# A change to a kernel

A Trainium2 kernel in raw Bass. Each change is traced through the code before it is run; then its result is given, and at the end why.

## The inputs

From the reference program:

~~~python
D_MODEL = 1024
BATCH = 1
SEQ = 512
DEPTH = 1
HEAD_DIM = 64
N_SB = 4
N_MOBA = 4
N_FOX = 4
N_DSA = 4
BRANCH_W = 4 * HEAD_DIM
N_BRANCH = 4
Q_BLOCK = 128
MOBA_BLOCK = 256
MOBA_TOPK = 3
MOBA_Q_CHUNK = 32
DSA_TOPK = 256
IDX_HEADS = 8
IDX_DIM = 32
T5_BUCKETS = 32
T5_MAX_DIST = 128
D_FF = 2816
CONV_W = 3
RMS_EPS = 1e-6
NEG_BIG = -1e30
IN_SIZES = (
    [BRANCH_W] * 3
    + [BRANCH_W] * 3
    + [BRANCH_W] * 3 + [N_FOX]
    + [BRANCH_W, HEAD_DIM, HEAD_DIM]
    + [IDX_HEADS * IDX_DIM, IDX_DIM, IDX_HEADS]
)
P_IN = int(sum(IN_SIZES))
IN_SPLITS = tuple(int(v) for v in np.cumsum(IN_SIZES)[:-1])
DEPTH_2 = 2
MIX_WIDTH = D_MODEL
N_GROUPS = 4
GROUP_WIDTH = MIX_WIDTH // N_GROUPS
EPS = 1e-6
ROPE_THETA = 10000.0
MLA_HEADS = 4
MLA_NOPE = 64
MLA_ROPE = 32
MLA_V = GROUP_WIDTH // MLA_HEADS
MLA_Q_LORA = 256
MLA_KV_LORA = 128
ATTN_BLOCK = 128
SG_HEADS = 4
SG_CHUNK = 128
SG_HALF = GROUP_WIDTH
HG_HEADS = 4
HG_KEY = 128
HG_VAL = GROUP_WIDTH // HG_HEADS
RET_QK = 64
def setup_inputs(seed=0):
    out = dict(first_inputs(seed))
    for name, value in second_inputs(seed + 1).items():
        if name != "x":
            out[name + "_2"] = value
    return out
def setup_inputs(seed=0):
    import zlib
    import numpy as np
    out = dict(_drawn_inputs(seed))
    spreads = {}
    factors = {}
    for name, (base, spread) in spreads.items():
        noise = np.random.default_rng([zlib.crc32(name.encode()), seed]).standard_normal(out[name].shape)
        drawn = base * np.exp(spread * noise) if base else spread * noise
        out[name] = __import__('jax').numpy.asarray(drawn.astype(out[name].dtype))
    for name, factor in factors.items():
        out[name] = (out[name] * factor).astype(out[name].dtype)
    return out
~~~

## The kernel

This version passes the check below. Parts that the changes do not touch are left out, as marked.

~~~python
import itertools
from contextlib import ExitStack
import numpy as np
import concourse.bass as bass
from concourse import mybir
F32 = mybir.dt.float32
F32R = mybir.dt.float32r
U8 = mybir.dt.uint8
I32 = mybir.dt.int32
ACT = mybir.ActivationFunctionType
ALU = mybir.AluOpType
AX = mybir.AxisListType
P = 128
S = 512
TT = S // P
# ... lines 16 to 18 left out
FC = FF // P
HD = 64
NH = 4
# ... lines 22 to 36 left out
              fxf=2304, dsq=2308, dsk=2564, dsv=2628, ixq=2692, ixk=2948, ixw=2980)
B_COLS = dict(cq=0, ckv=256, zu=416, zv=672, hq=928, hf=1440, hi=1952, hg=2208,
# ... lines 39 to 45 stand in the diff
A_NROWS = 32 + 2 * FC
L_ROWS = dict(ffn1=0, mix=8, q=16, kv=18, sg=19, lb=21, hg=25, ret=27, ffn2=29, ple=37)
# ... lines 48 to 122 left out
    key = [np.exp((P - 1 - p).astype(f32) * g) for g in lg]
# ... lines 124 to 143 left out
    def up(self, *what):
        self.n += self.unit
        if what:
            self.same(*what)
        return self.sem, self.unit
    def same(self, *what):
        assert what not in self.book.marks, what
        self.book.marks[what] = (self.name, self.n)
class Engine(Count):
    def at(self, *what):
        known = self.book.known
        if known is None:
            return self.sem, 1
        name, n = known.marks[what]
        return self.book.sems[name], n
    def last(self):
        return self.sem, self.n
def program(nc, x, out, k, scratch, book):
# ... lines 162 to 185 left out
    sb("between", [P, 48])
# ... lines 187 to 191 left out
    def C(name, rows=slice(0, P)):
        a, n = CONST_AT[name]
        return const[rows, a:a + n]
    spot = [0]
    def area(n, at=None):
# ... lines 197 to 236 left out
    def operand(at, n=DC):
        return chunks(ar[:, at:at + n * S], n)
    yh, yl = operand(0), operand(4096)
    mh, ml = operand(9216), operand(13312)
# ... lines 241 to 267 left out
    zu, zv = chunks(area(1024)), area(1024).rearrange("p (i d) -> p i d", i=TT)
# ... lines 269 to 285 left out
    hn = chunks(area(1024))
    hT = chunks(area(1024))
    gnt = chunks(area(1024))
# ... lines 289 to 291 left out
    sgw = area(512, scratch_at + 2184 + 1024).rearrange("p (h s) -> p h s", h=NH)
    sgwT = area(512).rearrange("p (h s) -> p h s", h=NH)
    sgb = area(P)
    sgbb = chunks(area(256))
# ... lines 296 to 310 left out
    bank = [ctx.enter_context(nc.psum_tensor(f"bank{i}", [P, S], F32)) for i in range(8)]
    SC, PT, OB = bank[4:6], bank[6], bank[7]
# ... lines 313 to 317 left out
    T = Engine(book, book.sems["tensor_done"], "tensor_done")
    V = Engine(book, book.sems["vector_done"], "vector_done")
    A = Engine(book, book.sems["scalar_done"], "scalar_done")
    Q = Engine(book, book.sems["stores"], "stores")
# ... lines 322 to 327 left out
    Q.unit = 16
    pair_of = {}
    done_at = {}
    block = ctx.enter_context(nc.Block())
    ident = C("ident")
    @block.sync
    def _(sp):
        def load(dst, src, *what):
            sp.dma_start(dst, src).then_inc(*loads.up(*what))
        def rowload(dst, src, n):
            load(dst[0:n, :], src.rearrange("(c q) -> c q", q=P))
        def piece(*parts):
            s = load_at.n % 2
            for dst, src in parts:
                if load_at.n >= 2:
                    sp.wait_ge(split, 2 * load_at.n - 2)
                sp.dma_start(dst(raw[:, s, :]), src).then_inc(landed[s], 16)
# ... lines 345 to 358 left out
        def slab(w, c0):
            whole(w, c0)
            whole(w, c0 + P)
# ... lines 362 to 365 left out
        sp.dma_start(xraw, x.rearrange("(i p) d -> p i d", p=P)).then_inc(*first_loads.up())
        sp.dma_start(const[:, :], k["const"]).then_inc(*first_loads.up("x"))
# ... lines 368 to 401 left out
        def ffn(w_gate, w_up, w_down, between=None):
# ... lines 403 to 417 left out
        up = k["w_up"][0]
        ffn(up[:, 0:FF], up[:, FF:2 * FF], k["w_down"][0])
        for l in range(LAYERS):
# ... lines 421 to 425 left out
            def tables(n):
                if n == 2:
                    sp.wait_ge(*Q.at("added", "c", DC - 1))
                    load(pos_i.bitcast(I32), k["positions_2"].to_broadcast([P, S]), "pos")
                if n == 8:
                    sp.wait_ge(*Q.at("pos_in"))
# ... lines 432 to 439 left out
            whole(w, B_COLS["ckv"] + HD)
            slab(w, B_COLS["hi"])
            slab(w, B_COLS["hq"] + 256)
            for name in ("rq", "rv", "rk"):
                slab(w, B_COLS[name])
            two_rows(at_layer("mla_w_uq"), 0, 0, NH * MLA_D)
            ukv = at_layer("mla_w_ukv").rearrange("p (h c) -> p h c", h=NH)
            def keys_or_values(i):
                return (lambda slot: slot[:, 256 * i:256 * i + 256].rearrange("p (h c) -> p h c", h=NH),
                        ukv[:, :, i * HD:i * HD + HD])
            piece(keys_or_values(0), keys_or_values(1))
            for name in ("zu", "zv"):
                slab(w, B_COLS[name])
            sp.wait_ge(*Q.at("hn", 1, l))
            load(sgw, at_layer("sg_w_s").rearrange("(h t) s -> t h s", h=NH))
            load(sgb[0:NH, :], at_layer("sg_b_s"), "sg", l)
            for name in ("rg", "hg"):
                slab(w, B_COLS[name])
            proj("lout", at_layer("w_out"))
            def ple_input(n):
                if n == FC + 8:
                    sp.wait_ge(*Q.at("hidden", f"g{l}", FC - 1))
# ... lines 462 to 464 left out
            for j in range(4):
                slab(pg, j * 256)
# ... lines 467 to 469 left out
        for i in range(TT):
            sp.wait_ge(*Q.at("out_ready", i))
            sp.dma_start(rows[:, i, :], outrow[:, i, :]).then_inc(*Q.up("stored", i))
        sp.wait_ge(*Q.last())
# ... lines 474 to 487 left out
    def _(pe):
        slabs = {}
        turn = [0]
        def slab_start(key, wide=False, ring=2):
            s = (turn[0] + 1) % (3 if wide else ring)
            turn[0] = s
            if s in slabs:
                pe.wait_ge(*T.at("evac", *slabs[s]))
            slabs[s] = key
            pair_of[key] = s
            return s
# ... lines 499 to 518 left out
        def gemm_fm(key, rhs, ready=None, order=range(DC), wide=False):
# ... lines 520 to 541 left out
        def gemm_half(key, rhs, b, wide=False):
# ... lines 543 to 561 left out
        def both_slots_fm(key, rhs):
# ... lines 563 to 567 left out
            ins.then_inc(*T.up("gemm", *key))
# ... lines 569 to 580 left out
        now = [0]
        def grains_fm(key, rhs, ring=2):
# ... lines 583 to 599 left out
        def grains_tm(key, rhs, ring=2):
# ... lines 601 to 625 left out
                yield "end" if tiles[0] else None
# ... lines 627 to 639 left out
        def attention(tag, score, value, mode, between=None, begun=None, behind=None):
            def scores(u):
                hh, i = u // TT, u % TT
                if u >= 2:
                    pe.wait_ge(*T.at("score_used", tag, u - 2))
                score(SC[u % 2], hh, i).then_inc(*T.up("score", tag, u))
            scores(0)
            scores(1)
            if begun:
                begun()
            for u in range(NH * TT):
                hh, i = u // TT, u % TT
                pe.wait_ge(*T.at("prob", tag, u))
                if u >= 1:
                    pe.wait_ge(*T.at("probT", tag, u - 1))
                p = (prob if mode == 1 else lprob)[:, u % 2, :]
                pt = (probT if mode == 1 else lprobT)[:, u % 2, :]
                for j in range(i + 1):
                    ins = pe.transpose(PT[:, j * P:j * P + P], p[:, j * P:j * P + P], ident)
                ins.then_inc(*T.up("turned", tag, u))
                if u + 2 < NH * TT:
                    scores(u + 2)
                if between:
                    between(u)
                pe.wait_ge(*T.at("probT", tag, u))
                r = hh % 2 * HD
                for j in range(i + 1):
                    ins = pe.matmul(OB[r:r + HD, i * P:i * P + P], value(hh, j), pt[:, j * P:j * P + P],
                                    start=(j == 0), stop=(j == i))
                ins.then_inc(*T.up("pv", tag, u))
                if behind:
                    behind(u)
# ... lines 672 to 778 left out
        def branch(key, rhs2, wide=False):
# ... lines 780 to 819 left out
        def ffn(tag, rhs, after, far, between=lambda q, kk: None):
# ... lines 821 to 827 left out
            for q in range(4):
                s = slab_start((tag, "d", q), True)
                for kk in range(FC // 2):
# ... lines 831 to 843 left out
                    def second(b):
                        for i in range(2):
                            end = kk == FC // 2 - 1 and i == 1
# ... lines 847 to 873 left out
        for l in range(LAYERS):
# ... lines 875 to 888 left out
            def rotations(key, first, n, ready):
                s = slab_start(key)
                pe.wait_ge(*T.at("evac", *ready))
# ... lines 892 to 894 left out
                ins.then_inc(*T.up("gemm", *key))
                done_at[key] = now[0]
                yield "end"
            def latent_queries(j):
# ... lines 899 to 908 left out
                else:
                    ins.then_inc(*T.up("gemm", "uq", j, l))
# ... lines 911 to 913 left out
            def latent_keys():
# ... lines 915 to 918 left out
                ins.then_inc(*T.up("gemm", "uk", l))
                done_at["uk", l] = now[0]
                yield "end"
            def latent_values():
                s = slab_start(("uv", l))
                ins = token_major(s, kv_in, piece_cols(256, 512, 256))
                piece_used(ins, "gemm", "uv", l)
# ... lines 926 to 949 stand in the diff
                done_at["sgm", l] = now[0]
                yield "end"
            stream = itertools.chain(
                grains_tm(("hi", l), xk), rotations(("rot", 2, l), NH, 1, ("ckv", l)), grains_fm(("hq", 1, l), xk),
                grains_fm(("rq", l), xk), grains_tm(("rv", l), xk), grains_fm(("rk", l), xk),
# ... lines 955 to 961 stand in the diff
                while due[0] > 0 and stop[0] != now[0]:
                    due[0] -= 1
                    if next(stream, None) == "end":
                        stop[0] = now[0]
# ... lines 966 to 1000 left out
            def recurrence_out(hh):
                r = hh % 2 * HD
                where = {(1, 0): 0, (2, 1): 1, (3, 2): 2, (2, 0): 3, (3, 1): 4, (3, 0): 5}
                if hh == 0:
                    pe.wait_ge(*T.at("evac", "hi", l))
                    pe.wait_ge(*T.at("ms_read", f"kv{l}"))
                if hh == 2:
                    pe.wait_ge(*T.at("gin", "h", 0, l))
# ... lines 1009 to 1017 left out
                ins.then_inc(*T.up("hg_pv", hh, l))
            def mean_square(tag, c, psum, src):
                pe.wait_ge(*T.at("gsq", tag, c, l))
                pe.matmul(psum[:, :], C("group"), src, start=True, stop=True).then_inc(*T.up("gms", tag, c, l))
# ... lines 1022 to 1038 left out
            def recurrence_ends():
# ... lines 1040 to 1042 left out
                mean_square("h", 1, OB, gnt[:, 0, :])
            def ret_swaps(n0):
                for n in (n0, n0 + 1):
                    src = (rq, rk)[n // 2][:, n % 2, :]
                    if n >= 2:
                        pe.wait_ge(*T.at("ret_rot", n - 2, l))
                    pe.matmul(bank[2 + n % 2][:, :], C("swap"), src, start=True, stop=True)\
                        .then_inc(*T.up("ret_swap", n, l))
# ... lines 1051 to 1056 stand in the diff
                return slice(i * P, i * P + P)
            def ret_turn():
                for c in range(2):
                    pe.wait_ge(*T.at("ret_rot", 2 + c, l))
                    for j in range(TT - 1):
                        ins = pe.transpose(bank[2 + c][:, chunk(j)], rk[:, c, chunk(j)], ident)
                    ins.then_inc(*T.up("ret_turned", c, l))
            def ret_states():
                pe.wait_ge(*T.at("ret_keys", l))
                for hh in range(NH):
                    r = hh % 2 * HD
                    for j in range(TT - 1):
                        a = (hh // 2 * 3 + j) * HD
                        ins = pe.matmul(bank[2][r:r + HD, a:a + HD], gnr[hh // 2][:, j * P + r:j * P + r + HD],
# ... lines 1071 to 1076 stand in the diff
                    ins = pe.matmul(bank[3][:, chunk(i)], heads(rk, hh)[:, chunk(i)], heads(rq, hh)[:, chunk(i)],
                                    start=True, stop=True)
                ins.then_inc(*T.up("ret_score", hh, l))
# ... lines 1080 to 1086 stand in the diff
                for i in range(TT):
                    ins = pe.matmul(bank[2][r:r + HD, chunk(i)], rv[:, i, hh * HD:hh * HD + HD], rw[:, hh % 2, chunk(i)],
# ... lines 1089 to 1091 left out
                                        rqd[r:r + HD, hh // 2, chunk(i)], start=False, stop=True)
                ins.then_inc(*T.up("ret_pv", hh, l))
# ... lines 1094 to 1117 stand in the diff
                    ret_out(2)
                    ret_out(3)
# ... lines 1120 to 1132 stand in the diff
                if (q, kk) in ((2, 5), (3, 7)):
                    c = q - 2
# ... lines 1135 to 1137 left out
                    for i in range(TT):
                        ins = pe.transpose(OB[:, i * P:i * P + P], pin[:, i, c * P:c * P + P], ident)
# ... lines 1140 to 1165 left out
    def _(act):
        def copy_pair(key, dst, scale=1.0, f=ACT.Copy):
            s = evac_start(key)
            for b in range(2):
                ins = act.activation(dst[b], bank[2 * s + b][:, :], f, scale=scale)
                ins.then_inc(*A.up(*(("evac", *key) if b == 1 else ())))
        def evac_start(key):
            act.wait_ge(*A.at("gemm", *key))
            return pair_of[key]
        def copy_tm(key, dst, f=ACT.Copy):
            copy_pair(key, [dst[:, 2 * b:2 * b + 2, :].rearrange("p i d -> p (i d)") for b in range(2)], f=f)
        def first_parts(tag, src, dst, ready="xn"):
            for i, a in enumerate(src):
                if ready:
                    act.wait_ge(*A.at(*((ready, i) if ready == "mixed" else (ready, tag, i))))
                act.activation(dst[:, i, :], a, ACT.Copy).then_inc(*A.up("xh", tag, i))
        def normed_input(tag, after, c, gain, dst, first_gain=None):
            act.wait_ge(*A.at("added", after, c))
            act.activation(dst[:, c, :], h[:, c, :], ACT.Copy, scale=gain[:, c:c + 1]).then_inc(*A.up("xh", tag, c))
# ... lines 1185 to 1206 left out
        hk8 = [h[:, i, :] for i in range(DC)]
# ... lines 1208 to 1214 stand in the diff
                if u >= 2:
                    act.wait_ge(*A.at("turned", tag, u - 2))
# ... lines 1217 to 1222 stand in the diff
                n = (u % TT + 1) * P
                act.wait_ge(*A.at("turned", tag, u))
                act.activation(lprobT[:, u % 2, 0:n], PT[:, 0:n], ACT.Copy).then_inc(*A.up("probT", tag, u))
                if between:
                    between(u)
                if u % (2 * TT) == 2 * TT - 1:
                    c = u // (2 * TT)
                    act.wait_ge(*A.at("pv", tag, u))
                    act.activation(cq[:, c, :], OB[:, :], ACT.Copy).then_inc(*A.up("o", tag, c))
        def attentions(tags, between):
# ... lines 1233 to 1241 left out
            for v in range(len(tags) * m):
# ... lines 1243 to 1247 left out
                act.activation(probT[:, u % 2, 0:n], PT[:, 0:n], ACT.Copy).then_inc(*A.up("probT", tag, u))
# ... lines 1249 to 1251 left out
        def out_half(tag, u, b):
            c = u // (2 * TT)
            act.wait_ge(*A.at("pv", tag, u))
            if b and c == 0:
                act.wait_ge(*A.at("branch_split", b - 1))
                if b >= 2:
                    act.wait_ge(*A.at("evac", "branch", b - 2, DC // 2 - 1))
            act.activation(attn[:, c, :], OB[:, :], ACT.Copy).then_inc(*A.up("o", tag, c))
            act.wait_ge(*A.last())
            act.activation(op_hi[:, b % 2 * 2 + c, :], attn[:, c, :], ACT.Copy).then_inc(*A.up("branch_first", b, c))
        def gate_on(b, g, dst):
            s = evac_start(("gate", b, g))
            if b < 3 and 4 * b + g >= 2:
                act.wait_ge(*A.at("evac", "branch", *divmod(4 * b + g - 2, DC // 2)))
            for c in range(2):
                act.activation(dst[:, c, :], bank[2 * s + c][:, :], other_table(ACT.Sigmoid))\
                    .then_inc(*A.up(*(("evac", "gate", b, g) if c else ())))
        def decay_table(hh):
            s = evac_start(("fxt", hh))
            act.wait_ge(*A.at("score_used", "mb", 4 * hh + 3))
            act.activation(bias[:, hh, :], bank[2 * s][:, :], ACT.Copy).then_inc(*A.up("evac", "fxt", hh))
        def latent_keys_in():
            s = evac_start(("dsf",))
            for a in range(2):
                act.activation(dsk[a * HD:a * HD + HD, :], bank[2 * s][0:HD, :], ACT.Copy).then_inc(*A.up())
            for a in range(4):
                act.activation(ixk[32 * a:32 * a + 32, :], bank[2 * s + 1][0:32, :], ACT.Copy).then_inc(*A.up())
            act.activation(zlog[0:NH, 0:S], bank[2 * s + 1][HD:HD + NH, :], ACT.Copy).then_inc(*A.up("evac", "dsf"))
        def latent_values_in():
            s = evac_start(("dst",))
            for b in range(2):
                src = bank[2 * s + b][:, :].rearrange("p (i d) -> p i d", i=2)
                dst = dsv[:, 2 * b:2 * b + 2, :]
                act.activation(dst[:, :, 0:HD], src[:, :, HD:P], ACT.Copy).then_inc(*A.up())
                act.activation(dst[:, :, HD:], src[:, :, P + 32:P + 40], ACT.Copy)\
                    .then_inc(*A.up(*(("evac", "dst") if b else ())))
        def stick_breaking():
# ... lines 1289 to 1301 left out
            for u in range(NH * TT):
# ... lines 1303 to 1308 left out
                act.activation(probT[:, u % 2, 0:n], PT[:, 0:n], ACT.Copy).then_inc(*A.up("probT", "sb", u))
# ... lines 1310 to 1315 left out
        for c in range(DC):
            act.wait_ge(*A.at("x_turned", c))
            act.activation(h[:, c, :], SC[c % 2][:, :], ACT.Copy).then_inc(*A.up("x_in", c))
        act.wait_ge(*A.at("cols_turned"))
        n = LAYERS * L_NROWS
        act.activation(pcol[:, 0:A_NROWS], PT[:, 0:A_NROWS], ACT.Copy).then_inc(*A.up())
        act.activation(convw.rearrange("p j c -> p (j c)"), PT[:, 128:128 + 6 * FC], ACT.Copy).then_inc(*A.up())
        act.activation(lcol[:, :], PT[:, 264:264 + n], ACT.Copy).then_inc(*A.up("cols_in"))
# ... lines 1324 to 1328 left out
        act.activation(t5_rev[0:8, 0:512], OB[0:8, :], ACT.Copy).then_inc(*A.up("t5_kept"))
# ... lines 1330 to 1341 left out
        for i in range(8):
            act.wait_ge(*A.at("flip", i))
            act.activation(bias[:, i, :], SC[i % 2][:, :], ACT.Copy).then_inc(*A.up("bias", i))
# ... lines 1345 to 1372 left out
        def ffn(tag, after, far, between=lambda n: None):
# ... lines 1374 to 1407 left out
        for l in range(LAYERS):
# ... lines 1409 to 1412 left out
            def sigmoids(j):
                act.wait_ge(*A.at("evac", "hf", j, l))
# ... lines 1415 to 1432 left out
            def rows_in(name, dst, f=ACT.Copy):
                s = evac_start((name, l))
                for i in range(TT):
                    act.activation(dst[:, i, :], bank[2 * s + i // 2][:, i % 2 * 256:i % 2 * 256 + 256], f,
                                   scale=rcol[:, i:i + 1]).then_inc(*A.up(*(("evac", name, l) if i == TT - 1 else ())))
            def level_copy(n):
# ... lines 1439 to 1443 left out
                if lv == 0 and hh >= 2:
                    act.wait_ge(*A.at("hg_pv", hh - 2, l))
# ... lines 1446 to 1449 left out
            def latent_in(n):
                for j in range(2):
                    if done_at["uq", j, l] == n:
                        s = evac_start(("uq", j, l))
                        act.wait_ge(*A.at("lvl", 3 * UNIT_LEVELS - 1, l))
                        for b in range(2):
                            ins = act.activation(qh[2 * j + b][0:MLA_D, :], bank[2 * s + b][0:MLA_D, :], ACT.Copy,
                                                 scale=MLA_D ** -0.5)
                            ins.then_inc(*A.up(*(("evac", "uq", j, l) if b else ())))
                if done_at["uk", l] == n:
                    s = evac_start(("uk", l))
                    for hh in range(NH):
                        ins = act.activation(kh[hh][0:HD, :], bank[2 * s + hh // 2][hh % 2 * HD:hh % 2 * HD + HD, :],
                                             ACT.Copy)
                        ins.then_inc(*A.up(*(("evac", "uk", l) if hh == 3 else ())))
                if done_at["uv", l] == n:
                    copy_pair(("uv", l), [a.rearrange("p i d -> p (i d)") for a in mv])
            def group_square(tag, c, dst, src):
                act.activation(dst, src, ACT.Square).then_inc(*A.up("gsq", tag, c, l))
# ... lines 1469 to 1473 left out
            act.activation(rcol[:, :], PT[:, 0:TT], ACT.Copy).then_inc(*A.up("rcol_in", l))
# ... lines 1475 to 1492 left out
            for n in range(UNITS):
# ... lines 1494 to 1498 left out
                if lv in (2, 4):
                    act.wait_ge(*A.at("off", hh, lv // 4, l))
                    if lv == 2 and hh:
                        act.wait_ge(*A.at("hg_pv", hh - 1, l))
                    a, b = (0, 512) if lv == 2 else (512, 768)
                    act.activation(off[:, a:b], PT[:, 0:b - a], ACT.Copy).then_inc(*A.up("offs", hh, lv // 4, l))
# ... lines 1505 to 1508 left out
                if n == 2:
                    act.wait_ge(*A.at("evac", "ckv", l))
                    for i, t in enumerate((gnt[:, 1, :], qtmp)):
                        act.activation(t, cq[:, i, :], ACT.Square).then_inc(*A.up("sq", f"q{l}", i))
                    act.activation(gnt[:, 0, :], ckv, ACT.Square).then_inc(*A.up("sq", f"kv{l}", 0))
# ... lines 1514 to 1526 left out
                if (hh, lv) == (2, 3):
                    act.wait_ge(*A.at("hg_pv", 1, l))
                    act.activation(hn[:, 0, :], OB[:, :], ACT.Copy).then_inc(*A.up("gin", "h", 0, l))
                    act.wait_ge(*A.last())
                    group_square("h", 0, gnt[:, 0, :], hn[:, 0, :])
# ... lines 1532 to 1541 stand in the diff
                    act.activation(dst[:, c, :], dst[:, c, :], f).then_inc(*A.up(*((name, l) if c else ())))
            def lout_first(i):
                src = (cq, zu, hgate, rgate)[i // 2][:, i % 2, :]
                act.activation(lout_operand(i)[0], src, ACT.Copy).then_inc(*A.up("xh", f"lout{l}", i))
            def between(u):
                if u == 0:
                    root(OB[:, :], "gms", "h", 1, l)
# ... lines 1549 to 1561 left out
                if u in (6, 10):
                    act.wait_ge(*A.at("ret_pv", 1 if u == 6 else 3, l))
                    act.activation(gnr[0], bank[2][:, :], ACT.Copy).then_inc(*A.up("gin", "r", u // 10, l))
# ... lines 1565 to 1574 left out
                for name, dst in (("rg", rgate), ("hg", hgate)):
                    if done_at[name, l] == LATENT + u - 1:
# ... lines 1577 to 1592 stand in the diff
                normed_input(f"f2{l}", f"lout{l}", c, lgain(l, "ffn2"), yh)
            ffn(f"g{l}", f"f2{l}", True)
            for c in range(DC):
                if c == 6:
                    act.wait_ge(*A.at("early_used", f"g{l}"))
                    for n in range(2):
                        act.wait_ge(*A.at("p_turned", l, n))
                        act.activation(op_hi[:, n, :], OB[:, :], ACT.Copy).then_inc(*A.up("p_first", l, n))
# ... lines 1601 to 1607 left out
            for j in range(4):
                act.wait_ge(*A.at("evac", "gate", f"p{l}", j))
# ... lines 1610 to 1640 left out
    def _(v):
        def evac_start(key):
            v.wait_ge(*V.at("gemm", *key))
            return pair_of[key]
        def last():
            v.wait_ge(*V.last())
        def tt(out, a, b, op, *what):
            v.tensor_tensor(out, a, b, op).then_inc(*V.up(*what))
# ... lines 1649 to 1684 left out
        def norm(tag, src, dst, g, first=None, second=None):
            rstd(SC[0][:, :], (tag,))
            for i in range(len(src) + 1):
                if i < len(src):
                    stt(dst[i], src[i], g[:, i:i + 1], nrm[:, 1, :], ALU.mult, ALU.mult, "xn", tag, i)
                if i and first is not None:
# ... lines 1691 to 1697 stand in the diff
                last()
                v.tensor_reduce(stat[:, u % 2, 0:1], SC[u % 2][:, 0:n], AX.X, ALU.max).then_inc(*V.up())
                last()
                ts(stat[:, u % 2, 1:2], stat[:, u % 2, 0:1], -1.0, None, ALU.mult, None, "negmax", tag, u)
            def shares(u):
                n = (u % TT + 1) * P
                v.wait_ge(*V.at("score_used", tag, u))
                v.reciprocal(stat[:, u % 2, 3:4], stat[:, u % 2, 2:3]).then_inc(*V.up())
                last()
                ts(lprob[:, u % 2, 0:n], lprob[:, u % 2, 0:n], stat[:, u % 2, 3:4], None, ALU.mult, None,
                   "prob", tag, u)
# ... lines 1709 to 1714 stand in the diff
                    shares(u + 1)
                between(u)
        def attentions(runs, between):
            m = NH * TT
            def peak(w):
# ... lines 1720 to 1728 left out
                if tag == "fx" and i == 0:
                    v.wait_ge(*V.at("evac", "fxt", hh))
# ... lines 1731 to 1760 left out
        def gate_branch(b, g, gate, tmp):
            s = evac_start(("branch", b, g))
            v.wait_ge(*V.at("evac", "gate", b, g))
# ... lines 1764 to 1814 left out
        for u in range(NH * TT):
            n = (u % TT + 1) * P
            sp, pr, z = soft[:, u % 2, 0:n], prob[:, u % 2, 0:n], SC[u % 2][:, 0:n]
# ... lines 1818 to 1823 left out
            v.tensor_tensor_scan(pr[:, ::-1], sp[:, ::-1], sp[:, ::-1], 0.0, ALU.add, ALU.bypass).then_inc(*V.up())
# ... lines 1825 to 1830 left out
        v.wait_ge(*V.at("evac", "dst"))
# ... lines 1832 to 1934 left out
        def gated(tag, after, far, between=lambda n: None):
# ... lines 1936 to 2023 left out
        for l in range(LAYERS):
# ... lines 2025 to 2102 left out
            def masked(n):
                hh, lv, _ = place(n)
                v.wait_ge(*V.at("lvl", n, l))
                if lv == 3:
                    v.wait_ge(*V.at("lvl_used", n - 1, l))
                if lv == 3 and hh >= 2:
                    v.wait_ge(*V.at("hg_pv", hh - 2, l))
                last()
                v.memset(stat[:, 0, 3:4], 0.0).then_inc(*V.up())
                m = levels[:, lv * P:lv * P + P][:, None, :].to_broadcast([P, TT, P])
                v.copy_predicated(scT[:, hh % 2, :].rearrange("p (i t) -> p i t", i=TT), m,
                                  SC[n % 2][:, :].rearrange("p (i t) -> p i t", i=TT)).then_inc(*V.up("lvl_used", n, l))
            def rotated(n):
                for j in range(3):
                    if done_at["rot", j, l] == n:
                        s = evac_start(("rot", j, l))
                        for i in range(1 if j == 2 else 2):
                            x0 = kpe if j == 2 else qh[2 * j + i][64:96, :]
                            t0 = qtmp[64:96, :]
                            last()
                            tt(t0, bank[2 * s + i][64:96, :], rope[64:96, 3, :], ALU.mult)
                            tt(x0, x0, rope[64:96, 2, :], ALU.mult)
                            last()
                            tt(x0, x0, t0, ALU.add)
                        V.same("evac", "rot", j, l)
            def recurrence_normed(c):
                rstd_last(("h", c, l))
                stt(hn[:, c, :], hn[:, c, :], g("hg")[:, c:c + 1], nrm[:, 1, :], ALU.mult, ALU.mult, "hn", c, l)
# ... lines 2131 to 2139 left out
            for n in range(UNITS):
# ... lines 2141 to 2151 left out
                if n == 1:
                    s = evac_start(("ckv", l))
                    tt(ckv, bank[2 * s][:, :], hrstd, ALU.mult)
# ... lines 2155 to 2161 stand in the diff
                if lv == 3 and hh < NH - 1:
                    tail(hh + 1)
                if lv == 5 and hh < NH - 1:
                    carried(hh + 1)
                if n == 5:
                    rstd_first(OB[:, :], (f"q{l}",))
# ... lines 2168 to 2177 left out
                if n == 15:
                    rstd_last((f"kv{l}",), None, hn[:, 1, :], gnt[:, 1, :])
                    stt(ckv, ckv, g("kv")[:, 0:1], hn[:, 1, :], ALU.mult, ALU.mult, "xn", f"kv{l}", 0)
                if n == 17:
                    rest(f"kv{l}", 0, ckv, op_hi[:, 2, :], op_lo[:, 2, :])
                if done_at["hq", 1, l] == n - 1:
                    rows_out(("hq", 1, l), hq[:, 2:4, :])
                if done_at["rq", l] == n - 1:
# ... lines 2186 to 2192 stand in the diff
                    recurrence_normed(0)
# ... lines 2194 to 2201 stand in the diff
                    t0 = rw[:, n % 2, :]
                    v.wait_ge(*V.at("ret_swap", n, l))
# ... lines 2204 to 2219 left out
            def gated_group(c):
                rstd(bank[3][:, :], ("r", c, l))
                stt(gnr[1], bank[2][:, :], g("ret")[:, c:c + 1], nrm[:, 1, :], ALU.mult, ALU.mult)
                last()
                v.wait_ge(*V.at("rg", l))
                tt(rgate[:, c, :], rgate[:, c, :], gnr[1], ALU.mult, "gout", "r", c, l)
            def between(u):
                for name, dst in (("zu", zu), ("rg", rgate), ("hg", hgate)):
# ... lines 2228 to 2239 stand in the diff
                    for c in range(2):
                        y = sgy[:, c, :]
                        last()
                        stt(y.rearrange("p (i t) -> p i t", i=TT),
                            bank[2 * s + c][:, :].rearrange("p (i t) -> p i t", i=TT),
                            g("sg")[:, c:c + 1], sgbb[:, c:c + 1, :].to_broadcast([P, TT, P]), ALU.mult, ALU.add)
                    V.same("evac", "sgm", l)
                    last()
                    for c in range(2):
# ... lines 2249 to 2260 stand in the diff
                        tt(rqd[:, c, :].rearrange("p (i t) -> p i t", i=TT),
# ... lines 2262 to 2268 stand in the diff
                    for j in (1, 2):
                        last()
                        for c in range(2):
                            stt(ret_state[:, c, j, :], ret_state[:, c, j - 1, :], R("chunk", c, 1), sums_of[:, c, j, :],
# ... lines 2273 to 2284 stand in the diff
                    layer_norm(2 * u - 11)
                if u == 10:
# ... lines 2287 to 2295 left out
                    last()
# ... lines 2297 to 2315 stand in the diff
            def ple_in(q):
                if q == 3:
                    for n in range(2):
                        v.wait_ge(*V.at("p_first", l, n))
                        tt(op_lo[:, n, :], OB[:, :], op_hi[:, n, :].bitcast(F32), ALU.subtract, "p_split", l, n)
# ... lines 2321 to 2382 left out
~~~

## The check

Each version is built for the chip and then run in the instruction-level simulator with its race detector on. The run must end, and the outputs must be finite and agree with the reference within bounds. A version can fail by a data race, a semaphore race, a deadlock, NaN or inf, wrong values, a read of memory that it has not written, or a refusal by the build. The simulator fills memory that was never written with NaN and refuses most reads of bytes that still belong to an earlier tile.

## Change 1, to the kernel above

~~~diff
--- before.py
+++ after.py
@@ -39,7 +39,7 @@
               rq=2464, rk=2720, rv=2976, rg=3232)
 SB_BEHIND = ("mbq", "mbk", "mbv", "dsq", "ix", "dst", "fxq", "fxk")
 ROUNDS = [(2 * u, 2 * u + 1) for u in range(16)] + [(32 + u,) for u in range(16)]
-LOUT_ORDER = (6, 0, 4, 5, 2, 3, 7, 1)
+LOUT_ORDER = (6, 0, 7, 4, 5, 2, 3, 1)
 UNITS = NH * UNIT_LEVELS
 LATENT = 100
 A_ROWS = dict(mix=0, ffn=8, fin1=16, fin2=24, conv_b=32)
@@ -926,24 +926,23 @@
                 done_at["uv", l] = now[0]
                 yield "end"
             def spatial_weights():
-                s = slab_start(("sgw", l), False, 1)
                 pe.wait_ge(*T.at("sg", l))
                 for i in range(NH):
-                    pe.transpose(bank[2 * s][:, i * P:i * P + P], sgw[:, i, :], ident)
+                    ins = pe.transpose(bank[3][:, i * P:i * P + P], sgw[:, i, :], ident)
+                ins.then_inc(*T.up("sgw_turned", l))
+            def spatial_biases():
+                pe.wait_ge(*T.at("ret_prefix", l))
                 hs = C("headsel", slice(0, NH)).rearrange("p (c q) -> p c q", c=2)
                 for c in range(2):
-                    ins = pe.matmul(bank[2 * s + 1][:, c * P:c * P + P], hs[:, c, :], sgb[0:NH, :], start=True,
-                                    stop=True)
-                ins.then_inc(*T.up("gemm", "sgw", l))
-                done_at["sgw", l] = now[0]
-                yield "end"
+                    ins = pe.matmul(bank[2][:, c * P:c * P + P], hs[:, c, :], sgb[0:NH, :], start=True, stop=True)
+                ins.then_inc(*T.up("sgb_spread", l))
             def spatial_mix():
                 s = slab_start(("sgm", l), False, 1)
                 pe.wait_ge(*T.at("zv_normed", l))
                 for c in range(2):
-                    for hh in (2 * c, 2 * c + 1):
-                        r = hh % 2 * HD
-                        for i in range(TT):
+                    for i in range(TT):
+                        for hh in (2 * c, 2 * c + 1):
+                            r = hh % 2 * HD
                             ins = pe.matmul(bank[2 * s + c][r:r + HD, i * P:i * P + P],
                                             zv[:, i, hh * HD:hh * HD + HD], sgwT[:, hh, :], start=True, stop=True)
                 ins.then_inc(*T.up("gemm", "sgm", l))
@@ -955,7 +954,7 @@
                 latent_queries(0), latent_queries(1), latent_keys(), rotations(("rot", 0, l), 0, 2, ("uq", 0, l)),
                 rotations(("rot", 1, l), 2, 2, ("uq", 1, l)), latent_values(), grains_fm(("zu", l), xk, 1),
                 grains_tm(("zv", l), xk, 1), grains_fm(("rg", l), xk, 1), grains_fm(("hg", l), xk, 1),
-                spatial_weights(), spatial_mix())
+                spatial_mix())
             stop, due = [None], [0]
             def fill(n):
                 due[0] += n
@@ -1051,6 +1050,8 @@
             def score_mla(o, hh, i):
                 if hh == 0 and i < 2:
                     pe.wait_ge(*T.at("lvl_used", UNITS - 2 + i, l))
+                if hh == 2 and i == 0:
+                    pe.wait_ge(*T.at("evac", "rot", 1, l))
                 qk(o, qh[hh][0:MLA_D, :], kh[hh][0:MLA_D, :], i)
                 return diagonal(o, i, "causal")
             def chunk(i):
@@ -1071,6 +1072,8 @@
                                         rv[:, j, hh * HD:hh * HD + HD], start=True, stop=True)
                 ins.then_inc(*T.up("ret_states", l))
             def ret_score(hh):
+                if hh == 0:
+                    pe.wait_ge(*T.at("sgwT", l))
                 if hh:
                     pe.wait_ge(*T.at("ret_w", hh - 1, l))
                 for i in range(TT):
@@ -1080,7 +1083,7 @@
             def ret_out(hh):
                 r = hh % 2 * HD
                 if hh == 0:
-                    pe.wait_ge(*T.at("ret_prefix", l))
+                    pe.wait_ge(*T.at("sgbb", l))
                 if hh == 2:
                     pe.wait_ge(*T.at("gout", "r", 0, l))
                 pe.wait_ge(*T.at("ret_w", hh, l))
@@ -1094,24 +1097,32 @@
             def centred(c):
                 pe.wait_ge(*T.at("gin", "r", c, l))
                 pe.matmul(bank[2][:, :], R("centre"), gnr[0], start=True, stop=True).then_inc(*T.up("centred", c, l))
-            grains = {0: 2, 1: 2, 2: 2, 3: 2, 4: 2, 5: 2, 6: 2, 7: 2, 8: 2, 9: 2, 10: 2, 11: 1, 12: 1}
+            grains = {0: 2, 1: 2, 2: 2, 3: 2, 4: 2, 5: 2, 6: 2, 7: 2, 8: 1, 9: 2, 10: 1, 11: 1, 12: 1, 13: 1}
+            new_tile = (2, 5, 8, 13)
             def between(u):
                 now[0] = LATENT + u
-                if u < 2:
-                    ret_swaps(2 * u)
+                if u == 0:
+                    pe.wait_ge(*T.at("evac", "rot", 1, l))
+                    ret_swaps(0)
+                if u not in new_tile and u in grains:
+                    fill(1)
+                if u == 1:
+                    ret_swaps(2)
                 if u == 2:
                     ret_turn()
                 if u == 3:
                     ret_states()
+                    spatial_weights()
                 if 4 <= u < 8:
                     ret_score(u - 4)
+                if u == 4:
+                    spatial_biases()
                 if u in (7, 11):
                     centred(u // 11)
                 if u in (8, 12):
                     if u == 8:
                         pe.wait_ge(*T.at("ret_w", 3, l))
                     mean_square("r", u // 12, bank[3], gnr[1])
-                fill(1)
                 if u in (5, 6):
                     ret_out(u - 5)
                 if u == 10:
@@ -1120,13 +1131,13 @@
                 if u == 0:
                     pe.wait_ge(*T.at("ms_read", "h", 1, l))
             def behind_values(u):
-                fill(grains.get(u, 0) - 1)
-            for key in (("uv", l), ("rot", 1, l)):
+                fill(grains.get(u, 0) - (u not in new_tile and u in grains))
+            for key in ("uk", l), ("rot", 0, l):
                 pe.wait_ge(*T.at("evac", *key))
             pe.wait_ge(*T.at("k_rot", l))
             attention(f"ml{l}", score_mla, lambda hh, j: mv[j // 2][:, j % 2, hh * HD:hh * HD + HD], 2, between,
                       recurrence_ends, behind_values)
-            assert done_at["sgm", l] == LATENT + 12, done_at
+            assert done_at["hg", l] == LATENT + 12 and done_at["sgm", l] == LATENT + 13, done_at
             turn[0] = 1
             proj(f"lout{l}", [lout_operand(i) for i in range(DC)], LOUT_ORDER, f"f2{l}")
             def ple_turn(q, kk):
@@ -1208,7 +1219,7 @@
         n8 = [normed[:, i, :] for i in range(DC)]
         def two(a):
             return [a[:, 0, :], a[:, 1, :]]
-        def attention(tag, between):
+        def attention(tag, between, begun=None):
             def expo(u):
                 n = (u % TT + 1) * P
                 act.wait_ge(*A.at("negmax", tag, u))
@@ -1217,6 +1228,8 @@
                 act.activation(lprob[:, u % 2, 0:n], SC[u % 2][:, 0:n], ACT.Exp, bias=stat[:, u % 2, 1:2],
                                accum_out=stat[:, u % 2, 2:3]).then_inc(*A.up("score_used", tag, u))
             expo(0)
+            if begun:
+                begun()
             for u in range(NH * TT):
                 if u + 1 < NH * TT:
                     expo(u + 1)
@@ -1532,10 +1545,11 @@
                 if (hh, lv) == (2, 6):
                     root(PT[:, :], "gms", "h", 0, l)
             latent_in(UNITS - 1)
-            act.wait_ge(*A.at("hg_pv", 3, l))
-            act.activation(hn[:, 1, :], OB[:, :], ACT.Copy).then_inc(*A.up("gin", "h", 1, l))
-            act.wait_ge(*A.last())
-            group_square("h", 1, gnt[:, 0, :], hn[:, 1, :])
+            def begun():
+                act.wait_ge(*A.at("hg_pv", 3, l))
+                act.activation(hn[:, 1, :], OB[:, :], ACT.Copy).then_inc(*A.up("gin", "h", 1, l))
+                act.wait_ge(*A.last())
+                group_square("h", 1, gnt[:, 0, :], hn[:, 1, :])
             def gelu_or_silu(name, dst, f):
                 act.wait_ge(*A.at("evac", name, l))
                 for c in range(2):
@@ -1577,16 +1591,17 @@
                         gelu_or_silu(name, dst, other_table(ACT.Silu))
                         ln_exp()
                 if u == 14:
-                    act.wait_ge(*A.at("gout", "r", 0, l))
-                    act.wait_ge(*A.at("gout", "h", 1, l))
-                    for i in (6, 0, 4, 5):
+                    act.wait_ge(*A.at("gout", "r", 1, l))
+                    for i in (6, 0, 7):
                         lout_first(i)
                 if u == 15:
+                    act.wait_ge(*A.at("gout", "h", 1, l))
+                    for i in (4, 5):
+                        lout_first(i)
                     act.wait_ge(*A.at("sg_out", 1, l))
-                    act.wait_ge(*A.at("gout", "r", 1, l))
-                    for i in (2, 3, 7):
+                    for i in (2, 3):
                         lout_first(i)
-            attention(f"ml{l}", between)
+            attention(f"ml{l}", between, begun)
             act.wait_ge(*A.at("o", f"ml{l}", 1))
             lout_first(1)
             for c in range(DC):
@@ -1691,7 +1706,7 @@
                     rest(tag, i - 1, dst[i - 1], first[:, i - 1, :], second[:, i - 1, :])
         hk8 = [h[:, i, :] for i in range(DC)]
         n8 = [normed[:, i, :] for i in range(DC)]
-        def attention(tag, between):
+        def attention(tag, between, begun=None):
             def peak(u):
                 n = (u % TT + 1) * P
                 v.wait_ge(*V.at("score", tag, u))
@@ -1709,6 +1724,8 @@
             for u in range(NH * TT):
                 if u == 0:
                     peak(0)
+                    if begun:
+                        begun()
                     shares(0)
                 if u + 1 < NH * TT:
                     peak(u + 1)
@@ -2155,7 +2172,7 @@
                     tt(kpe, bank[2 * s + 1][64:96, :], hrstd[64:96, :], ALU.mult, "evac", "ckv", l)
                 if n == 2:
                     sums(1)
-                if n == 6:
+                if n == 9:
                     sums(2)
                 if n == 11:
                     sums(3)
@@ -2186,7 +2203,10 @@
                     rows_out(("rq", l), rq)
                 if done_at["rk", l] == n - 1:
                     rows_out(("rk", l), rk, HD ** -0.5)
-                rotated(n - 1)
+                if n == 8:
+                    rotated(done_at["rot", 2, l])
+                if n == UNITS - 1:
+                    rotated(done_at["rot", 0, l])
                 if (hh, lv) == (3, 0):
                     rstd_first(PT[:, :], ("h", 0, l))
                 if (hh, lv) == (3, 2):
@@ -2194,8 +2214,9 @@
                 if n == 3 * UNIT_LEVELS + 1:
                     for i in range(NH):
                         v.tensor_copy(kh[i][64:96, :], kpe).then_inc(*V.up(*(("k_rot", l) if i == NH - 1 else ())))
-            rotated(UNITS - 1)
-            masked(UNITS - 1)
+                if n == UNITS - 1:
+                    masked(n)
+            assert done_at["rot", 1, l] in (UNITS - 2, UNITS - 1)
             def ret_rotated(n0):
                 for n in (n0, n0 + 1):
                     x0 = (rq, rk)[n // 2][:, n % 2, :]
@@ -2228,12 +2249,6 @@
                     if done_at[name, l] == LATENT + u - 1:
                         last()
                         rows_out((name, l), dst)
-                if done_at["sgw", l] == LATENT + u - 1:
-                    s = evac_start(("sgw", l))
-                    tt(sgwT, bank[2 * s][:, :].rearrange("p (h t) -> p h t", h=NH),
-                       C("tril")[:, None, :].to_broadcast([P, NH, P]), ALU.mult)
-                    v.tensor_copy(sgbb.rearrange("p c t -> p (c t)"), bank[2 * s + 1][:, 0:2 * P])\
-                        .then_inc(*V.up("evac", "sgw", l))
                 if done_at["sgm", l] == LATENT + u - 1:
                     s = evac_start(("sgm", l))
                     v.wait_ge(*V.at("zu", l))
@@ -2249,12 +2264,10 @@
                         tt(zu[:, c, :], zu[:, c, :], sgy[:, c, :], ALU.mult, "sg_out", c, l)
                 if u == 0:
                     rstd_first(OB[:, :], ("h", 1, l))
-                if u == 1:
-                    recurrence_normed(1)
                 if u < 2:
                     ret_rotated(2 * u)
-                if u in (9, 14):
-                    gated_group(u // 14)
+                if u in (9, 13):
+                    gated_group(u // 13)
                 if u == 2:
                     for c in range(2):
                         last()
@@ -2262,7 +2275,9 @@
                            rq[:, c, :].rearrange("p (i t) -> p i t", i=TT),
                            R("query", c)[:, None, :].to_broadcast([P, TT, P]), ALU.mult)
                 if u == 3:
-                    v.wait_ge(*V.at("ret_states", l))
+                    v.wait_ge(*V.at("sgw_turned", l))
+                    tt(sgwT, bank[3][:, :].rearrange("p (h t) -> p h t", h=NH),
+                       C("tril")[:, None, :].to_broadcast([P, NH, P]), ALU.mult, "sgwT", l)
                     sums_of = bank[2][:, 0:6 * HD].rearrange("p (c j d) -> p c j d", c=2, j=3)
                     for c in range(2):
                         v.tensor_copy(ret_state[:, c, 0, :], sums_of[:, c, 0, :]).then_inc(*V.up())
@@ -2273,12 +2288,18 @@
                                 ALU.mult, ALU.add, *(("ret_prefix", l) if j + c == 3 else ()))
                 if 4 <= u < 8:
                     w = u - 4
+                    if w == 0:
+                        v.wait_ge(*V.at("sgb_spread", l))
+                        v.tensor_copy(sgbb.rearrange("p c t -> p (c t)"), bank[2][:, 0:2 * P])\
+                            .then_inc(*V.up("sgbb", l))
                     v.wait_ge(*V.at("ret_score", w, l))
                     if w >= 2:
                         v.wait_ge(*V.at("ret_pv", w - 2, l))
                     tt(rw[:, w % 2, :].rearrange("p (i t) -> p i t", i=TT),
                        bank[3][:, :].rearrange("p (i t) -> p i t", i=TT),
                        R("within", w)[:, None, :].to_broadcast([P, TT, P]), ALU.mult, "ret_w", w, l)
+                if u == 4:
+                    recurrence_normed(1)
                 if u in (6, 7):
                     v.wait_ge(*V.at("evac", "zv", l))
                     layer_norm(2 * u - 12)
@@ -2297,19 +2318,19 @@
                     for i in range(TT):
                         ts(zv[:, i, :], zv[:, i, :], sgst[:, i, 3:4], None, ALU.mult, None)
                     V.same("zv_normed", l)
-                if u == 12:
+                if u == 14:
                     v.wait_ge(*V.at("hg", l))
                     last()
                     for c in range(2):
                         tt(hgate[:, c, :], hgate[:, c, :], hn[:, c, :], ALU.mult, "gout", "h", c, l)
                 if u == 15:
-                    for i in (6, 0, 4, 5):
+                    for i in (6, 0, 7, 4, 5):
                         lout_rest(i)
             def lout_rest(i):
                 src = (cq, zu, hgate, rgate)[i // 2][:, i % 2, :]
                 rest(f"lout{l}", i, src, *lout_operand(i))
-            attention(f"ml{l}", between)
-            for i in (2, 3, 7, 1):
+            attention(f"ml{l}", between, lambda: rotated(done_at["rot", 1, l]))
+            for i in (2, 3, 1):
                 lout_rest(i)
             proj(f"lout{l}", f"f2{l}", g("ffn2"), yh, yl)
             gated(f"g{l}", f"f2{l}", True)
~~~

### Trace

1. The hunks, in the diff's order.
 - `LOUT_ORDER` becomes (6, 0, 7, 4, 5, 2, 3, 1).
 - PE `spatial_weights` leaves the slab ring. It writes `bank[3]` and raises `sgw_turned`. The new `spatial_biases` writes `bank[2]` columns 0:256 and raises `sgb_spread`. `spatial_mix` swaps two loops.
 - The filler stream loses `spatial_weights()`.
 - `score_mla` gains a wait on `evac rot 1` for head 2.
 - `ret_score(0)` waits on `sgwT`, and `ret_out(0)` waits on `sgbb` in place of `ret_prefix`.
 - PE `between` gets new grain counts, `spatial_weights()` at u=3 and `spatial_biases()` at u=4. The entry waits and an assert change.
 - ACT moves the `hg_pv 3` copy and its square into `begun`, and reorders `lout_first`.
 - V gains `begun`; `sums(2)` moves to n=9; `rotated` and `masked` move.
 - V `between`: the old `sgw` evacuation goes, `recurrence_normed(1)` moves from u=1 to u=4, `sgwT` is written at u=3 and `sgbb` at u=4, and the second `gated_group` moves to 13 and the h gate to 14. The `lout_rest` lists follow.

2. `LOUT_ORDER`. ACT makes first parts in the order 6, 0, 7, 4, 5, 2, 3, then 1. V's rests are 6, 0, 7, 4, 5, then 2, 3, 1. All eight indices appear once on each side, in the same order as the tuple. ACT's waits fit: `gout r 1` precedes part 7, `gout h 1` precedes 4 and 5, and `sg_out 1` precedes 2 and 3. This closes.

3. `bank[3]` at u=3. Is it free when the transposes start? Its previous contents are `ret_turn` for c=1, written at u=2. `ret_states` runs just before on PE and begins with `pe.wait_ge(*T.at("ret_keys", l))`, then reads `gnr[hh // 2]` for both halves, so the keys mark stands after the second half was taken out of `bank[3]`. Then four transposes fill columns 0:512 of one bank, exactly 2 KiB per partition. V reads it after `v.wait_ge(*V.at("sgw_turned", l))`, and `ret_score(0)` waits on `sgwT` before it overwrites the bank. The bank handoff closes.

4. The removed `ret_states` wait on V. `sums_of` in `bank[2]` is still read at u=3. `sgw_turned` is raised by a later PE instruction than `ret_states`, and the Trainium skill (TensorE page) states that MATMULs complete in program order; a transpose is a MATMUL. The larger count therefore covers the smaller. This closes.

5. `bank[2]` at u=4. PE waits on `ret_prefix`, then writes 2 x 128 columns. V waits on `sgb_spread`, copies `[:, 0:2 * P]` to `sgbb`, and raises `sgbb`. `ret_out(0)` at u=5 waits on `sgbb`. V's mark for `sgbb` comes after `ret_prefix` in the same queue, so the replaced wait is not weaker. PE's u=4 order is `ret_score(0)`, then the biases; V's is `sgb_spread`, then `ret_score 0`. Neither PE step needs V's u=4 work, since `ret_score(0)` needs only `sgwT` from u=3. No cycle lies here.

6. Source of the new read: who writes `sgw` before PE reads it at u=3? The SP queue does:
 `sp.wait_ge(*Q.at("hn", 1, l))`
 `load(sgw, at_layer("sg_w_s")...)`
 `load(sgb[0:NH, :], at_layer("sg_b_s"), "sg", l)`.
 PE keeps `pe.wait_ge(*T.at("sg", l))`. The data is therefore ordered, but the load depends on `("hn", 1, l)`.

7. Where is `("hn", 1, l)` raised? `recurrence_normed(c)` ends with `stt(hn[:, c, :], ..., "hn", c, l)`. With c=1 it was called at `if u == 1:`, a line the diff removes. The call now stands as `if u == 4: recurrence_normed(1)`, after the `4 <= u < 8` block. The unit loop calls only `recurrence_normed(0)`. `same` asserts that a mark is made once, so no second place can raise this mark. `Q.at` looks the mark up by name, so SP's wait becomes V's count at u=4.

8. Question: do these waits close a ring? Run layer l by hand.
 - V, u=0 to 2: `peak`, `shares`, `between`, with the swaps and rotations. It enters `between(3)` and reaches `v.wait_ge(*V.at("sgw_turned", l))`.
 - PE, u=3: it passes `prob 3`, `probT 2`, turns unit 3 and writes scores for unit 5. In `between(3)` it issues `ret_states()`, then `spatial_weights()`, whose first line waits for `sg`.
 - SP: after the `zv` slabs it stops at `hn 1` before either load.
 - V can raise `hn 1` only in `between(4)`, which follows `between(3)` in its queue.
 So V waits for PE, PE waits for SP, SP waits for V. In the old code V raised `hn 1` at u=1 and the `sgw` turn ran later from the stream, so the ring was open.

9. Could some wait be met by another path? V's semaphore counts V's own instructions. The Trainium skill lists VectorE's queue as strict FIFO, so nothing after the blocked wait runs and V's count stays below the `hn 1` mark. `sg` is a mark on the loads counter, after the two loads that SP has not issued; further loads come later in the same SP program. `sgw_turned` needs the transposes behind PE's wait. No alternative raises any of the three.

10. Would the machine stop sooner? At the start of attention PE issues scores 0 and 1, then `recurrence_ends`. V runs `peak(0)` and then `rotated(done_at["rot", 1, l])`; ACT runs `expo(0)`, which needs only `negmax 0`, then `begun`, whose `gsq` lets PE's mean square go. PE's `between(0)` waits on `evac rot 1`, raised by V's `begun` before `shares(0)`. Head 2's first score is unit 8, issued at u=6, far after that. These close. The `rot 2` move to n=8 and `sums(2)` to n=9 touch lines partly left out; nothing printed breaks them.

11. The grain table. Stream totals and the assert `done_at["hg", l] == LATENT + 12` rest on grain bodies left out, so they cannot be counted; the numbers have the look of a recorded run. The alias of the earlier `sgwT` write with the scratch area also rests on lines left out.

12. Weighing. The bank handoffs, the `lout` orders and the rotated waits close. One fault is certain on every schedule: SP's untouched wait on `hn 1` before the `sgw` load, against V's wait on `sgw_turned` at u=3 with `recurrence_normed(1)` behind it at u=4. It is met in the first layer, before any output is stored. The forecast is a deadlock among SP, PE and V.

Verdict before the run: it deadlocks (chance of passing: 3 in 100).

### Result

The version deadlocked.

~~~text
DeadlockException: Deadlock detected!
simulate(): machine quiescent with 47 timeline(s) still parked — deadlock:
  core 0 I-1042: parked on SemWait { wait: SyncWait { sync_type: semaphore, id: 101, ant_name: Some("vector_done"), wait_mode: sem_ge_imm, wait_value: Some(1194), wait_reg: None }, receive_overhead_ns: 0 }
  core 0 I-13915: parked on SemWait { wait: SyncWait { sync_type: semaphore, id: 107, ant_name: Some("loads"), wait_mode: sem_ge_imm, wait_value: Some(608), wait_reg: None }, receive_overhead_ns: 29 }
  core 0 I-23465: parked on SemWait { wait: SyncWait { sync_type: semaphore, id: 101, ant_name: Some("vector_done"), wait_mo
~~~

## Trying a fix

Steps 6 to 8 found this fault. The message's `vector_done` wait for 1194 fits SP's `hn` 1 wait, and its `loads` wait for 608 fits PE's `sg` wait. The third is cut. `recurrence_normed(1)` must precede V's `sgw_turned` wait; u=1 keeps SP's buffer guard.

~~~diff
--- before.py
+++ after.py
@@ -2265,4 +2265,6 @@
                 if u == 0:
                     rstd_first(OB[:, :], ("h", 1, l))
+                if u == 1:
+                    recurrence_normed(1)
                 if u < 2:
                     ret_rotated(2 * u)
@@ -2299,6 +2301,4 @@
                        bank[3][:, :].rearrange("p (i t) -> p i t", i=TT),
                        R("within", w)[:, None, :].to_broadcast([P, TT, P]), ALU.mult, "ret_w", w, l)
-                if u == 4:
-                    recurrence_normed(1)
                 if u in (6, 7):
                     v.wait_ge(*V.at("evac", "zv", l))
~~~

V raises `hn` 1 in `between(1)`, so SP can issue both loads, PE can turn `sgw`, and V's wait at u=3 ends. The root that the normalisation needs comes from ACT's `between(0)`, as in the passing kernel. Both `sgwT` and `sgbb` are now written earlier over areas whose sharing is left out, and the grain counts may trip an assert or hide a race. Those are the main risks, and they weigh less than the closed ring. Chance of passing: 77 in 100.

The patched version passed the check.

The pass confirms that raising `hn` 1 at u=1 cures the ring, with no wait added; the patched version was not run on a chip. It gives up the move of `recurrence_normed(1)` to u=4. "must precede" holds only while SP keeps its `hn` 1 wait: that wait is another place to mend. What it guards is a guess at left-out lines. A call at the head of u=3 was not tried.

## Why change 1 failed

The deciding rule is the code's: a wait cannot be met by an increment that lies behind it in the ring. The passing kernel had the same SP wait. It was safe there because V raised `hn` 1 at u=1 without needing the weights, which were turned later from the stream. A chip would hang as well; the hang page of the Trainium skill lists unsatisfiable semaphore waits as a cause.

The trace in hindsight. The forecast before the first run was right, and steps 6 to 8 decided it. Step 3 rests in part on left-out lines for where `ret_keys` is raised. Step 8 leaves out the `fill(1)` that PE runs in `between(3)` before `ret_states()`; the ring is the same with it. Step 11's "the look of a recorded run" is a guess about the grain table. The patched version passed with the new grain counts and the earlier `sgwT` and `sgbb` writes in place, so no doubt on banks, grains or aliasing failed the check, though the alias that step 11 names stays on unprinted lines. The trace named no second fault, and the run showed none.

To carry over. When a consumer of a loaded buffer moves earlier, or a mark that its load waits for moves later, follow the load queue's own unchanged wait back to that mark, and check that its raiser does not sit behind a wait on the consumer.
